# A change to a kernel

A Trainium2 kernel in raw Bass. Each change is traced through the code before it is run; then its result is given, and at the end why.

## The inputs

From the reference program:

~~~python
D_MODEL = 1024
BATCH = 1
SEQ = 512
DEPTH = 2
GRID_W = 64
CTX_LEN = 256
N_EVEN = (DEPTH + 1) // 2
N_ODD = DEPTH // 2
MLA_HEADS = 8
MLA_Q_RANK = 384
MLA_KV_RANK = 256
MLA_NOPE = 64
MLA_ROPE = 32
MLA_V = 64
MLA_QK = MLA_NOPE + MLA_ROPE
GQA_HEADS = 8
GQA_KV_HEADS = 2
GQA_DIM = 64
EVEN_SPLITS = (MLA_Q_RANK, MLA_KV_RANK, MLA_ROPE, GQA_HEADS * GQA_DIM,
               GQA_KV_HEADS * GQA_DIM, GQA_KV_HEADS * GQA_DIM)
EVEN_IN = sum(EVEN_SPLITS)
EVEN_MIX = MLA_HEADS * MLA_V + GQA_HEADS * GQA_DIM
MLSTM_HEADS = 8
MLSTM_QK = 64
MLSTM_V = 128
MLSTM_CONV = 3
MLSTM_CHUNK = 64
ODD_SPLITS = (2 * MLSTM_HEADS * MLSTM_QK, MLSTM_HEADS * MLSTM_V, MLSTM_HEADS * MLSTM_V, 4 * MLSTM_HEADS)
ODD_IN = sum(ODD_SPLITS)
D_FF = 2816
FFN_CONV = 3
Q_BLOCK = 128
ROPE_THETA = 10000.0
EPS = 1e-6
DEPTH_2 = 1
CHUNK = 64
HEAD_DIM = 64
A_HEADS = 4
A_LEFT_CHUNKS = 8
A_BAND = (A_LEFT_CHUNKS + 1) * CHUNK
REL_CLIP = 128
B_HEADS = 4
IDX_HEADS = 4
IDX_DIM = 64
TOPK_MAX = 256
def setup_inputs(seed=0):
    out = dict(first_inputs(seed))
    for name, value in second_inputs(seed + 1).items():
        if name != "x":
            out[name + "_2"] = value
    return out
def setup_inputs(seed=0):
    import zlib
    import numpy as np
    out = dict(_drawn_inputs(seed))
    spreads = {}
    factors = {'norm1_g': 3.468,
     'ffn_conv_b': 6.473,
     'mla_qa_g': 8.0,
     'mla_kva_g': 8.0,
     'mla_q_g': 8.0,
     'mla_k_g': 8.0,
     'gqa_q_g': 8.0,
     'gqa_k_g': 8.0,
     'ml_conv_b': 6.783,
     'ml_out_g': 4.331,
     'g_mix_2': 3.97,
     'qk_gain_a_2': 8.0,
     'rel_bias_2': 8.0,
     'qk_gain_b_2': 8.0,
     'g_idx_k_2': 7.298,
     'conv_b_2': 3.386,
     'lru_ba_2': 36.422,
     'lru_bx_2': 25.45,
     'b_gate_2': 22.596,
     'g_ffn_2': 4.125}
    for name, (base, spread) in spreads.items():
        noise = np.random.default_rng([zlib.crc32(name.encode()), seed]).standard_normal(out[name].shape)
        drawn = base * np.exp(spread * noise) if base else spread * noise
        out[name] = __import__('jax').numpy.asarray(drawn.astype(out[name].dtype))
    for name, factor in factors.items():
        out[name] = (out[name] * factor).astype(out[name].dtype)
    return out
~~~

## The kernel

This version passes the check below. Parts that the changes do not touch are left out, as marked.

~~~python
from contextlib import ExitStack, contextmanager
import numpy as np
import concourse.bass as bass
from concourse import mybir
F32 = mybir.dt.float32
F32R = mybir.dt.float32r
BF16 = mybir.dt.bfloat16
ALU = mybir.AluOpType
ACT = mybir.ActivationFunctionType
AX = mybir.AxisListType
P = 128
D, KD = 1024, 8
# ... lines 13 to 17 left out
EPS = 1e-6
# ... lines 19 to 37 left out
        self.sem, self.base = sem, 0
class Chain:
    def __init__(self, engine, count):
        self.engine, self.count, self.n, self.turn = engine, count, 0, None
    def step(self, instruction):
        instruction.then_inc(self.count.sem, 1)
        self.n += 1
    def sync(self):
        if self.turn is None:
            self.engine.wait_ge(self.count.sem, self.count.base + self.n)
        else:
            i, per = self.turn
            self.engine.wait_ge(self.count.sem, i * per + (self.count.base + self.n))
# ... lines 51 to 85 left out
        sem = lambda name: Count(stack.enter_context(nc.semaphore(name)))
        self.sb = lambda name, shape: stack.enter_context(nc.sbuf_tensor(name, shape, F32))
# ... lines 88 to 125 left out
        self.act_d = sem("act_d")
# ... lines 127 to 132 left out
        self.pool_a = sem("pool_a")
# ... lines 134 to 163 left out
        self.pool_chain = sem("pool_chain")
# ... lines 165 to 177 left out
        self.eps = self.sb("eps", [P, 1])
        self.root = self.sb("root", [P, 1])
# ... lines 180 to 222 left out
    def split_fresh_low(self, dve, on=None):
# ... lines 224 to 236 left out
        at = slice(half * floats // 2, half * floats // 2 + floats // 2)
# ... lines 238 to 264 left out
        at = slice(block * P, block * P + min(P, cols))
# ... lines 266 to 269 left out
        at = slice(t * P, t * P + P)
# ... lines 271 to 277 left out
        at = slice(block * P, block * P + P)
# ... lines 279 to 294 left out
        at = lambda block, rows: slice(block * P, block * P + rows)
# ... lines 296 to 322 left out
        at = 3584 if tokens == LAT else 512
        return self.psum[:, at:at + LAT]
    def v(self, name, k=0, n=1, rows=P):
        at, _ = VEC[name]
# ... lines 327 to 343 left out
        at = lo
# ... lines 345 to 377 left out
    filled, summed, turned = K.pe_a, K.pe_b, K.pe_c
    silu_ready, copied, squared, rooted = K.act_a, K.act_b, K.act_c, K.act_d
# ... lines 380 to 500 left out
    bias = K.v(f"ada_b{layer}", at, n)
# ... lines 502 to 507 left out
    def __init__(self, K, tokens, gain, scale, shift, y, inverted=False):
        self.K, self.parts, self.gain, self.scale, self.shift, self.y = K, spans(tokens), gain, scale, shift, y
# ... lines 510 to 520 left out
        K = self.K
# ... lines 522 to 531 left out
        K = self.K
# ... lines 533 to 539 left out
        K = self.K
# ... lines 541 to 556 left out
    def dve(self, dve, chain, between=None):
        K, nc = self.K, self.K.nc
# ... lines 559 to 605 left out
def project_stage(K, names, tokens, blocks, store, norm=None):
# ... lines 607 to 663 left out
        self.K, self.rows, self.junk, self.at = K, rows, junk, at
# ... lines 665 to 674 left out
        K, nc = self.K, self.K.nc
# ... lines 676 to 691 left out
        K, nc = self.K, self.K.nc
# ... lines 693 to 699 left out
class Modulation:
    def __init__(self, K, c_rows, junk, sums):
        self.K, self.c_rows, self.junk, self.sums = K, c_rows, junk, sums
# ... lines 703 to 708 left out
    def chunk(self, dve, g):
        K, nc = self.K, self.K.nc
        chain = Chain(dve, K.dve_chain)
# ... lines 712 to 714 left out
        for m, (j, row) in enumerate(blocks):
            col = 48 * row + 2 * c + j
            op = nc.vector.scalar_tensor_tensor(self.junk[:], K.ring[:, g % RING, j * D:j * D + D], 1.0,
                                                self.c_rows[:, row, :], ALU.mult, ALU.mult,
                                                accum_out=self.sums[:, col:col + 1])
# ... lines 720 to 726 left out
        K, nc = self.K, self.K.nc
        dve.wait_ge(K.w_used.sem, last + 1)
        chain = Chain(dve, K.dve_chain)
# ... lines 730 to 733 left out
class Squares:
    def __init__(self, K, sq, tokens, gather, spare):
        self.spare = spare[:, 768:]
        self.K, self.sq, self.tokens, self.gather = K, sq, tokens, gather
        self.pieces = spans(tokens) if tokens > LAT else [(0, CTX), (CTX, LAT)]
        self.squared, self.added, self.summed = K.sq_squared, K.sq_added, K.sq_summed
        self.rooted, self.inverted, self.tail_done = K.sq_rooted, K.sq_inverted, K.tail_lat
        self.columns = (K.psum[:, 3072:3076], K.psum[:, 3584:3586])
    def add_columns(self, a, e, buffer, start, stop):
        K = self.K
# ... lines 744 to 757 left out
        K, nc = self.K, self.K.nc
# ... lines 759 to 771 left out
        K, nc = self.K, self.K.nc
# ... lines 773 to 787 left out
    def act_end(self, act):
        K, nc = self.K, self.K.nc
        before = 0 if self.gather else KD - 1
        for n, (a, e) in ((1, (0, 4)), (2, (4, 6))) if self.tokens > LAT else ((2, (0, 4)),):
            act.wait_ge(self.summed.sem, self.summed.base + before + n)
            nc.scalar.activation(K.rcol[:, a:e], self.columns[n - 1 if self.tokens > LAT else 0], ACT.Sqrt, bias=K.eps[:],
                                 scale=1.0 / D).then_inc(self.rooted.sem, 1)
# ... lines 795 to 802 left out
        K = self.K
# ... lines 804 to 814 left out
        self.K, self.name, self.high, self.low, self.kt, self.tokens = K, name, high, low, kt, tokens
# ... lines 816 to 821 left out
        self.squares = Squares(K, sq, tokens, True, self.out(KD - 2)) if stats else None
# ... lines 823 to 825 left out
        K, nc = self.K, self.K.nc
# ... lines 827 to 842 left out
        K, nc = self.K, self.K.nc
# ... lines 844 to 853 left out
        K, nc, b = self.K, self.K.nc, KD - 1
# ... lines 855 to 865 left out
        K, nc = self.K, self.K.nc
# ... lines 867 to 899 left out
def ffn_stage(K, layer, part, tokens, high, low, out_gate, norm=None, beside=None, left=None):
    nc = K.nc
    name = f"w_up{layer}_{part}"
    first, kt, at = K.first(name), HIDDEN_PARTS[layer][part], sum(HIDDEN_PARTS[layer][:part])
# ... lines 904 to 906 left out
    K.begin_split([name, down_name], ahead=not last)
# ... lines 908 to 913 left out
    one = lambda ap: ap.rearrange("p o t -> p (o t)")
    mixed = beside is not None
# ... lines 916 to 922 left out
    with ExitStack() as stack:
# ... lines 924 to 953 left out
        def _(act):
# ... lines 955 to 959 left out
            def body(i, s, split=True):
# ... lines 961 to 967 left out
                if conv:
                    middle = K.vec[:, bass.ds(i * RING + (VEC[f"fcw{layer}"][0] + KF + at + s), 1)]
                    bias = K.vec[:, bass.ds(i * RING + (VEC[f"fcb{layer}"][0] + at + s), 1)]
                    nc.scalar.activation(g, ps[:, 0:tokens], ACT.Identity, bias=bias,
                                         scale=middle).then_inc(tap_ready.sem, 1)
# ... lines 973 to 1065 left out
def residual_split_stage(K, name, high, low, kt, per, tokens, gate, raw=None, ahead=True, stats=True,
# ... lines 1067 to 1081 left out
    with K.temp("sq", [P, 2, tokens]) as sq, nc.Block() as block:
        squares = Squares(K, sq, tokens, beside is None, K.pairs[(KD - 2) % pairs]) if stats else None
# ... lines 1084 to 1241 left out
def ffn(K, layer, tokens, gate, gain, scale=None, shift=None):
# ... lines 1243 to 1256 left out
def heads_stage(K, names, tiles, tokens, tables, rot, norm=None):
# ... lines 1258 to 1274 left out
    with ExitStack() as stack:
        sb = lambda name, shape: stack.enter_context(K.temp(name, shape))
# ... lines 1277 to 1331 left out
        def _(act):
            norm.act(act)
            for j in range(n + 1):
# ... lines 1335 to 1353 left out
                if j >= 1 and normal[j - 1]:
# ... lines 1355 to 1358 left out
                    nc.scalar.activation(std[0:r, 0:tokens], stat[0:r, 0:tokens], ACT.Sqrt,
                                         bias=K.eps[0:r], scale=t["scale"]).then_inc(std_ready.sem, 1)
# ... lines 1361 to 1423 left out
def token_major_stage(K, names, jobs, ones=None, ahead=True):
# ... lines 1425 to 1477 left out
def attention_stage(K, turns, steps_of, stage_q=None, stage_steps=0, stage_on_dve=False):
    nc = K.nc
    scored, transposed, summed = K.pe_a, K.pe_b, K.pe_c
    maxed, copied, out_ready, biased = K.dve_a, K.dve_b, K.dve_c, K.dve_d
    exped, staged = K.act_a, K.pool_a
# ... lines 1483 to 1487 left out
    with ExitStack() as stack:
        sb = lambda name, shape: stack.enter_context(K.temp(name, shape))
# ... lines 1490 to 1511 left out
        def _(pe):
            def body(i):
# ... lines 1514 to 1516 left out
                for m in range(n + 2):
# ... lines 1518 to 1523 left out
                    if m >= 2:
# ... lines 1525 to 1531 left out
                        mm.then_inc(summed.sem, 1)
# ... lines 1533 to 1540 left out
        def _(act):
            def body(i):
                for m, s in enumerate(steps_of(i)):
# ... lines 1544 to 1546 left out
                    nc.scalar.activation(prob[:, m % 2, 0:s["nk"]], src, ACT.Exp, bias=stats[:, 0, m % 4:m % 4 + 1],
                                         accum_out=stats[:, 1, m % 4:m % 4 + 1]).then_inc(exped.sem, 1)
            loop(act, body)
        @block.vector
        def _(dve):
# ... lines 1552 to 1554 left out
            def body(i):
                if stage_on_dve:
                    dve.wait_ge(scored.sem, i * n + (scored.base + 1))
                    stage_q(nc.vector, chain, i).then_inc(staged.sem, 1)
                steps = steps_of(i)
                for m in range(n + 2):
# ... lines 1561 to 1567 left out
                            chain.step(nc.vector.tensor_tensor(to, src, s["bias"], ALU.add))
# ... lines 1569 to 1577 left out
                    if m >= 2:
                        j = m - 2
                        dve.wait_ge(summed.sem, i * n + (summed.base + j + 1))
# ... lines 1581 to 1598 left out
def attend_stage(K, qT, kT, gqT, gkT, val, mixT, ident_r, c_high, c_low, row_lat):
# ... lines 1600 to 1606 left out
    data = lambda u: (slice(64 * (u % 2), 64 * (u % 2) + 64) if gqa(u) else slice(0, 96))
# ... lines 1608 to 1615 left out
    staged = lambda u: sum(1 + new_keys(w) for w in range(u + 1))
# ... lines 1617 to 1626 left out
    with ExitStack() as stack:
# ... lines 1628 to 1633 left out
        junk = stack.enter_context(K.temp("junk_row", [P, D], BF16))
# ... lines 1635 to 1642 left out
        def _(pe):
            def peak_piece(u, n):
                b, r = u % 2, full(u) if u > 0 else data(u)
                if n == 0:
                    pe.wait_ge(highs.sem, highs.base + staged(u))
# ... lines 1648 to 1713 left out
        def _(act):
# ... lines 1715 to 1725 left out
            for u in range(UNITS):
                for s in range(STEPS):
# ... lines 1728 to 1731 left out
                    nc.scalar.activation(prob[:, g % 3, :], scores(g), ACT.Exp).then_inc(exped.sem, 1)
# ... lines 1733 to 1800 left out
        def _(pool):
# ... lines 1802 to 1807 left out
            for u in range(UNITS):
# ... lines 1809 to 1819 left out
                pool.wait_ge(highs.sem, highs.base + staged(u))
# ... lines 1821 to 1832 left out
        self.K, self.inv, self.mixT = K, inv, mixT
# ... lines 1834 to 1888 left out
def front_stage(K, h_norm, c_high, c_low, low):
    nc = K.nc
    first = K.first("w_att_in")
    raw_done, summed, spread = K.pe_a, K.pe_b, K.pe_c
    act_read, high_done, rooted = K.act_a, K.act_b, K.act_c
    dve_read, consumed, inverted = K.dve_a, K.dve_b, K.dve_c
    added, rotated = K.pool_a, K.pool_b
# ... lines 1896 to 1906 left out
    with ExitStack() as stack:
# ... lines 1908 to 1919 left out
        def _(pe):
            def sum_heads(g):
# ... lines 1922 to 1927 left out
                mm.then_inc(summed.sem, 1)
# ... lines 1929 to 1959 left out
        def _(act):
            h_norm.act(act)
            squares = 0
            for b in range(BLOCKS_IN):
# ... lines 1964 to 1970 left out
                elif b in cpart:
                    nc.scalar.activation(c_high[:, cpart[b], :], raw, ACT.Identity,
                                         scale=gains[cpart[b]]).then_inc(high_done.sem, 1)
                if b in (6, 9):
                    op = nc.scalar.activation(csq[:, 0 if b == 6 else 1, :], raw, ACT.Square)
                elif b <= 4 or b in cpart:
                    if 2 <= squares <= 6:
                        act.wait_ge(summed.sem, summed.base + squares - 1)
                    elif squares == 7:
                        act.wait_ge(added.sem, added.base + 1)
# ... lines 1981 to 1985 left out
                if b == 5:
                    act.wait_ge(summed.sem, summed.base + 5)
                    nc.scalar.activation(rg, stat[:, 0:ALL], ACT.Sqrt, bias=K.eps[:],
                                         scale=1.0 / 64).then_inc(rooted.sem, 1)
        @block.vector
        def _(dve):
# ... lines 1992 to 2015 left out
            for b in range(BLOCKS_IN):
                if b % 2 == 0 and b >= 2:
                    K.split_low(dve, first + b // 2 + 1)
                if b == 6:
                    dve.wait_ge(rooted.sem, rooted.base + 1)
# ... lines 2021 to 2035 left out
        def _(pool):
# ... lines 2037 to 2046 left out
            for n, b in enumerate((7, 8, 10)):
                pool.wait_ge(act_read.sem, act_read.base + b + 1)
                if n == 1:
                    pool.wait_ge(added.sem, added.base + 1)
                to = csq[:, n // 2, :]
                nc.gpsimd.tensor_tensor(to, to, sq[:, (5 + n) % 2, :], ALU.add).then_inc(added.sem, 1)
# ... lines 2053 to 2058 left out
def latent_stage(K, qT, kT, c_high, c_low, low, val, ident_r):
    nc = K.nc
    fq, fk, fv = K.first("w_q"), K.first("w_kn"), K.first("w_va")
    raw_done, summed, spread, valued = K.pe_a, K.pe_b, K.pe_c, K.pe_d
    read, squared, rooted, kr_ready, act_valued = K.act_a, K.act_b, K.act_c, K.act_d, K.act_e
# ... lines 2064 to 2079 left out
    with ExitStack() as stack:
# ... lines 2081 to 2092 left out
        def _(pe):
            def side_free(uses):
                pe.wait_ge(consumed.sem, consumed.base + uses)
            def raw(j):
                if j >= 2:
                    pe.wait_ge(squared.sem, squared.base + (j - 1 if j < 8 else j))
# ... lines 2099 to 2103 left out
            def add_sums(lhs, rhs, start=False, stop=False):
                for a, e in spans(ALL):
                    mm = nc.tensor.matmul(stat[:, a:e], lhs, rhs[:, a:e], start=start, stop=stop)
                mm.then_inc(summed.sem, 1)
            def sums(j):
                n = j if j < 6 else j + 1
                pe.wait_ge(squared.sem, squared.base + n + 1)
# ... lines 2111 to 2128 left out
            def values(t):
                if t < 2:
                    pe.wait_ge(squared.sem, squared.base + 10 + t)
# ... lines 2132 to 2167 left out
            pe.wait_ge(rooted.sem, rooted.base + 2)
            add_sums(sel_ckv, csq[:, 1, :], start=True)
            pe.wait_ge(squared.sem, squared.base + 7)
# ... lines 2171 to 2206 left out
        def _(act):
            def root(to, of, scale, bias):
                nc.scalar.activation(to, of, ACT.Sqrt, bias=bias[:], scale=scale).then_inc(rooted.sem, 1)
            def square(n, of):
                if n >= 2:
                    act.wait_ge(summed.sem, summed.base + (n if n < 8 else n + 1))
                nc.scalar.activation(sq[:, n % 2, :], of, ACT.Square).then_inc(squared.sem, 1)
# ... lines 2214 to 2238 left out
            act.wait_ge(squared.sem, squared.base + 7)
            nc.scalar.activation(low[:, 5, :], low[:, 5, :], ACT.Identity, scale=K.v("mkr_g")).then_inc(kr_ready.sem, 1)
# ... lines 2241 to 2243 left out
            act.wait_ge(summed.sem, summed.base + 7)
            root(inv_q, stat[:, 0:ALL], 1.0 / 96, K.eps2)
            take(7)
            act.wait_ge(spread.sem, spread.base + 5)
            root(rkv[:], side[:, 0:6], 1.0 / CTX, K.eps)
# ... lines 2249 to 2254 left out
            act.wait_ge(summed.sem, summed.base + 13)
            root(inv_k, stat[:, 0:ALL], 1.0 / 96, K.eps2)
            for t in range(0, 6, 2):
                act.wait_ge(valued.sem, valued.base + t + 1)
                act.wait_ge(inverted.sem, inverted.base + 2)
                nc.scalar.activation(into(t), outof(t), ACT.Identity, scale=rkv[:, t:t + 1]).then_inc(act_valued.sem, 1)
# ... lines 2261 to 2268 left out
        def _(dve):
# ... lines 2270 to 2295 left out
            dve.wait_ge(rooted.sem, rooted.base + 1)
# ... lines 2297 to 2302 left out
            dve.wait_ge(rooted.sem, rooted.base + 2)
            nc.vector.reciprocal(inv_q, inv_q).then_inc(inverted.sem, 1)
            sines(2)
            dve.wait_ge(rooted.sem, rooted.base + 3)
# ... lines 2307 to 2314 left out
            dve.wait_ge(rooted.sem, rooted.base + 4)
# ... lines 2316 to 2341 left out
    for c, n in ((raw_done, 10), (summed, 13), (spread, 13), (valued, 7), (read, 10), (squared, 11), (rooted, 4),
# ... lines 2343 to 2347 left out
        sb = lambda name, shape: outer.enter_context(K.temp(name, shape))
# ... lines 2349 to 2372 left out
def layer0(K):
    mix0(K)
    ffn(K, 0, ALL, 5, K.v("norm2_0", 0, 8), scale=4, shift=3)
QK_ORDER = [4, 5, 6, 7, 0, 1, 2, 3]
def gate_conv_stage(K, qT, kT, keysT, floorT, top, norm):
# ... lines 2378 to 2380 left out
    tap, silu, soft_ready, floor_ready = K.act_a, K.act_b, K.act_c, K.act_d
# ... lines 2382 to 2390 left out
    with ExitStack() as stack:
        sb = lambda name, shape: stack.enter_context(K.temp(name, shape))
# ... lines 2393 to 2421 left out
        def _(act):
            chain = Chain(act, K.act_chain)
            def middle_tap(p):
# ... lines 2425 to 2428 left out
                nc.scalar.activation(buf[:, p % 2, 0:n], product_of(p)[:, 0:n], ACT.Identity,
                                     bias=K.vec[:, cb + b:cb + b + 1],
                                     scale=K.vec[:, cw + 8 + b:cw + 9 + b]).then_inc(tap.sem, 1)
# ... lines 2432 to 2442 left out
            chain.step(nc.scalar.activation(soft[:], soft[:], ACT.Exp, scale=-1.0))
            chain.sync()
            nc.scalar.activation(soft[:], soft[:], ACT.Ln, bias=K.ones[0:R, 0:1]).then_inc(soft_ready.sem, 1)
# ... lines 2446 to 2452 left out
            nc.scalar.activation(soft[:, 0:LAT], gx[:, 0:LAT], ACT.Exp, scale=-1.0).then_inc(floor_ready.sem, 1)
# ... lines 2454 to 2529 left out
HEADS = 8
def heads_of(K):
    return K.rinv[:, 0:LAT].rearrange("p (t c) -> p t c", t=4)
def mlstm_stage(K, qT, kT, keysT, floorT, top, val, sig, yT):
    nc = K.nc
    spread, scored, summed, turned = K.pe_a, K.pe_b, K.pe_c, K.pe_d
# ... lines 2536 to 2541 stand in the diff
    beyond = lambda s, d: (0, LAT) if s >= 4 else (((s + 1) * P, LAT) if d == 0 else (0, s * P))
    scores = lambda g: K.psum[:, 512 * (g % 2):512 * (g % 2) + 512]
    tops = lambda d, a, e: K.psum[:, 1024 + 512 * d + a:1024 + 512 * d + e]
    sums = lambda d, t: (2048 + 512 * d + 129 * t) if t < 3 else (3072 + 129 * d)
    turns = K.psum[:, 3584:4096]
    hs = lambda t: K.xT[:, t // 2, LAT + P * (t % 2):LAT + P * (t % 2) + P]
    with ExitStack() as stack:
        sb = lambda name, shape: stack.enter_context(K.temp(name, shape))
        half = lambda name, shape: stack.enter_context(K.temp(name, shape, F32R))
        kS, qS, qL = half("kS", [P, 2, ALL]), half("qS", [P, 2, LAT]), half("qL", [P, 2, LAT])
        own = lambda h: slice(64 * (h % 2), 64 * (h % 2) + 64)
        other = lambda h: own(h + 1)
# ... lines 2554 to 2559 stand in the diff
        weight = lambda h, d, s, a, e: prob[:, h % 2, d, s * LAT + a:s * LAT + e]
        corners = lambda h: prob[:, h % 2, :, 0:4 * (LAT + P)].rearrange("p d (s t) -> p d s t", s=4)[:, :, :, 0:P]
        @block.sync
        def _(sp):
            sp.dma_start(causal[:], K.d["causal"]).then_inc(K.loaded.sem, 16)
# ... lines 2565 to 2570 stand in the diff
                b, r, o = h % 2, own(h), other(h)
                if h >= 2:
                    pool.wait_ge(scored.sem, scored.base + JOBS * (h - 1))
                chain.step(nc.gpsimd.tensor_copy(qS[r, b, :], qT[r, h // 2, :]))
                chain.step(nc.gpsimd.tensor_copy(kS[r, b, :], kT[r, h // 2, :]))
                nc.gpsimd.tensor_copy(qS[o, b, :], qT[r, h // 2, :])
                chain.sync()
                for to in (r, o):
# ... lines 2579 to 2584 stand in the diff
            def spread_tops(h):
                if h == 0:
                    pe.wait_ge(staged.sem, staged.base + 1)
                else:
                    pe.wait_ge(weighed.sem, weighed.base + JOBS * h)
# ... lines 2590 to 2594 left out
            def score(h, j):
                g, s = JOBS * h + j, order[j]
                if j == 0 and h == 0:
                    pe.wait_ge(K.head_low.sem, K.head_low.base + 1)
                elif j == 0:
                    pe.wait_ge(staged.sem, staged.base + h + 1)
                if g >= 2:
                    pe.wait_ge(mixed.sem, mixed.base + g - 1)
                b, keys = h % 2, slice(s * P, s * P + P)
# ... lines 2604 to 2609 stand in the diff
                if h > 0:
# ... lines 2611 to 2623 stand in the diff
                    pe.wait_ge(out_ready.sem, out_ready.base + h)
                for t in range(4):
                    mm = nc.tensor.transpose(turns[:, t * P:t * P + P], hn[:, t, :], K.ident[:])
                mm.then_inc(turned.sem, 1)
            spread_tops(0)
            for h in range(HEADS + 1):
                now, one_back, two_back = h < HEADS, 1 <= h <= HEADS, h >= 2
                if now:
                    score(h, 0)
                    score(h, 1)
                if h == HEADS:
                    pe.wait_ge(out_ready.sem, out_ready.base + h - 2)
# ... lines 2636 to 2654 stand in the diff
        def _(act):
            def weigh(h, j):
                s = order[j]
                if j == 0:
                    act.wait_ge(diag_ready.sem, diag_ready.base + h + 1)
                for d in range(2):
                    lo, hi = beyond(s, d)
                    if hi > lo:
                        col = 32 * d + h
                        op = nc.scalar.activation(weight(h, d, s, lo, hi), tops(d, lo, hi), ACT.Exp,
                                                  bias=keysT[:, s, col:col + 1], scale=-1.0)
                op.then_inc(weighed.sem, 1)
            def weigh_corners(h):
                nc.scalar.activation(corners(h), corners(h), ACT.Exp, scale=-1.0)
            def read_first(h):
                act.wait_ge(den_ready.sem, den_ready.base + h + 1)
# ... lines 2671 to 2685 stand in the diff
            for h in range(-1, HEADS):
                ahead, back = h + 1 < HEADS, h >= 1
                if back:
                    read_first(h - 1)
                if ahead:
                    weigh(h + 1, 0)
                    weigh(h + 1, 1)
                    weigh_corners(h + 1)
# ... lines 2694 to 2700 stand in the diff
            chain = Chain(dve, K.dve_chain)
            def mix(h, j):
                g, s = JOBS * h + j, order[j]
                dve.wait_ge(scored.sem, scored.base + g + 1)
                dve.wait_ge(weighed.sem, weighed.base + g + 1)
# ... lines 2706 to 2709 left out
                op.then_inc(mixed.sem, 1)
            def open_corners(h):
                dve.wait_ge(spread.sem, spread.base + h + 1)
                if h >= 2:
                    dve.wait_ge(summed.sem, summed.base + 3 * (h - 1))
# ... lines 2715 to 2721 left out
            def divisors(h):
                dve.wait_ge(summed.sem, summed.base + 3 * h + 3)
# ... lines 2724 to 2737 left out
            def add_second(h):
                for t in range(4):
                    dve.wait_ge(first_read.sem, first_read.base + 4 * h + t + 1)
                    nc.vector.scalar_tensor_tensor(hs(t), K.psum[:, sums(1, t):sums(1, t) + P], den[:, 1, t:t + 1],
                                                   hs(t), ALU.mult, ALU.add).then_inc(added.sem, 1)
            def norm_heads(h):
                dve.wait_ge(rooted.sem, rooted.base + h + 1)
                if h > 0:
                    dve.wait_ge(turned.sem, turned.base + h)
                nc.vector.tensor_tensor(hn.rearrange("p (k u) c -> p k u c", k=2),
                                        K.xT[:, 0:2, LAT:ALL].rearrange("p k (u c) -> p k u c", u=2),
                                        ss[:].rearrange("p (k u) -> p k u", k=2).unsqueeze(3).broadcast_to([P, 2, 2, P]),
# ... lines 2750 to 2764 left out
            for h in range(HEADS + 1):
                now, one_back, two_back = h < HEADS, 1 <= h < HEADS, h >= 2
                if now:
                    mix(h, 0)
                    mix(h, 1)
                    for j in range(2, JOBS):
# ... lines 2771 to 2773 left out
                if one_back:
                    divisors(h - 1)
                if h + 1 < HEADS:
                    open_corners(h + 1)
                if one_back:
                    add_second(h - 1)
                if two_back:
                    put_out(h - 2)
# ... lines 2782 to 2788 stand in the diff
class LastHead:
    def __init__(self, K, floorT, sig, yT, hn, junk, den, ss):
        self.K, self.floorT, self.sig, self.yT, self.hn, self.junk, self.den, self.ss = K, floorT, sig, yT, hn, junk, den, ss
        self.summed = K.pe_c.base
# ... lines 2793 to 2796 left out
        at = (2048 + 512 * d + 129 * t) if t < 3 else (3072 + 129 * d)
# ... lines 2798 to 2801 left out
        K = self.K
# ... lines 2803 to 2807 left out
    def act(self, act, n):
        K, nc = self.K, self.K.nc
        if n == 1:
            act.wait_ge(K.last_divided.sem, K.last_divided.base + 1)
            for t in range(4):
                nc.scalar.activation(self.tokens(t), self.sums(0, t), ACT.Identity,
                                     scale=self.den[:, 0, t:t + 1]).then_inc(K.last_read.sem, 1)
        if n in (2, 3):
            chain = Chain(act, K.act_chain)
            for t in (0, 1) if n == 2 else (2, 3):
                act.wait_ge(K.last_added.sem, K.last_added.base + t + 1)
                chain.step(nc.scalar.activation(self.junk, self.tokens(t), ACT.Square, accum_out=self.ss[:, t:t + 1]))
                chain.sync()
            if n == 3:
                nc.scalar.activation(self.ss, self.ss, ACT.Sqrt, bias=K.eps[:], scale=1.0 / P).then_inc(K.last_rooted.sem, 1)
# ... lines 2823 to 2825 left out
    def dve(self, dve, chain, n):
        K, nc, den, ss, h = self.K, self.K.nc, self.den, self.ss, HEADS - 1
        if n == 0:
            dve.wait_ge(K.pe_c.sem, self.summed)
# ... lines 2830 to 2846 left out
        if n == 3:
            dve.wait_ge(K.last_rooted.sem, K.last_rooted.base + 1)
            chain.step(nc.vector.reciprocal(ss, ss))
            chain.sync()
            nc.vector.tensor_tensor(self.hn.rearrange("p (k u) c -> p k u c", k=2),
                                    K.xT[:, 0:2, LAT:ALL].rearrange("p k (u c) -> p k u c", u=2),
                                    ss.rearrange("p (k u) -> p k u", k=2).unsqueeze(3).broadcast_to([P, 2, 2, P]),
# ... lines 2854 to 2861 left out
def mix1(K):
    nc = K.nc
    with ExitStack() as outer:
        sb = lambda name, shape: outer.enter_context(K.temp(name, shape))
# ... lines 2866 to 2880 left out
        with K.temp("yT", [P, KD, LAT]) as yT:
            mlstm_stage(K, qT, kT, keysT, floorT, top, val, sig, yT)
            with K.split_weights(), K.activations(LAT), K.arena(val), \
                    K.temp("junk", [P, P]) as junk, K.temp("den", [P, 2, 4]) as den, K.temp("ss", [P, 4]) as ss:
                residual_split_stage(K, "w_ml_out", K.h_high, K.h_low, KD, 2, LAT, 2, raw=lambda k: yT[:, k, :],
                                     ahead=False, order=list(range(KD)),
                                     last=LastHead(K, floorT, sig, yT, heads_of(K), junk, den, ss))
def layer1(K):
    at = VEC["ada_b0"][0]
    K.mod = K.vec[:, at:at + 96].rearrange("p (j n) -> p n j", j=2)
    mix1(K)
    ffn(K, 1, LAT, 5, K.v("norm2_1", 0, 8), scale=4, shift=3)
TOPK = 128
TAKEN = -3e38
def values_stage(K, hd, iwT, iw, pen, rel, best, qpad, rl, val, cc):
# ... lines 2896 to 2899 left out
    weights_ready, added = K.dve_a, K.dve_b
# ... lines 2901 to 2907 left out
    with nc.Block() as block:
# ... lines 2909 to 2940 left out
        def _(act):
            K.split_fresh_high(act)
            K.split_high(act, gv + 1)
            for n in range(C + 8):
# ... lines 2945 to 2948 left out
                if n < V:
                    nk = P * (dots[n][0] + 1)
                    if n >= 2:
                        act.wait_ge(added.sem, added.base + n - 1)
# ... lines 2953 to 2955 left out
                else:
                    if n == C:
                        act.wait_ge(added.sem, added.base + V)
# ... lines 2959 to 2961 left out
        def _(dve):
# ... lines 2963 to 2970 left out
            for n, (t, h) in enumerate(dots):
                nk = P * (t + 1)
                score = pen[:, t, :]
                dve.wait_ge(taken.sem, taken.base + n + 1)
                w = iw[:, t, h:h + 1]
                if n % 4 == 0:
                    op = nc.vector.tensor_scalar(score[:, 0:nk], rl[:, n % 2, 0:nk], w, None, ALU.mult)
                else:
                    op = nc.vector.scalar_tensor_tensor(score[:, 0:nk], rl[:, n % 2, 0:nk], w, score[:, 0:nk],
                                                        ALU.mult, ALU.add)
                op.then_inc(added.sem, 1)
                dve.wait_ge(added.sem, added.base + n + 1)
                if n % 4 == 3:
                    chain.step(nc.vector.memset(score[0:64, nk - 64:nk], -BIG))
# ... lines 2985 to 3010 left out
    for c, n in ((weights_turned, 1), (done, C + 8), (taken, C + 8), (weights_ready, 1), (added, V)):
        c.base += n
def select_keys(K, dve, chain, pen, best):
    nc = K.nc
    for t in range(1, 4):
        nk = P * (t + 1)
        score = pen[:, t, 0:nk]
        for _ in range(TOPK // 8):
            chain.step(nc.vector.max(best[:], score))
            chain.sync()
            chain.step(nc.vector.match_replace(score, best[:], score, TAKEN))
            chain.sync()
        chain.step(nc.vector.tensor_scalar(score, score, TAKEN / 2, -BIG, ALU.is_gt, ALU.mult))
MERGE_ORDER = [0, 1, 2, 4, 5, 3, 6, 8, 9, 7, 10, 12, 13, 11, 14, 15]
def merge_stage(K, hd, cc, high, low):
# ... lines 3026 to 3030 left out
    gated, high_ready, rates_in, curves, rooted = K.act_a, K.act_b, K.act_c, K.act_d, K.act_e
# ... lines 3032 to 3051 left out
    root = lambda t: bank(4 + t) if t < 3 else K.rinv[:, 0:LAT]
    with ExitStack() as stack:
        sb = lambda name, shape: stack.enter_context(K.temp(name, shape))
# ... lines 3055 to 3113 left out
        def _(act):
# ... lines 3115 to 3117 left out
            def take_gate(n):
# ... lines 3119 to 3124 left out
                nc.scalar.activation(sg(n), gate_bank(n), ACT.Sigmoid,
                                     bias=K.v("b_gate", 8 * c + f)).then_inc(gated.sem, 1)
# ... lines 3127 to 3132 left out
            def rates(t):
                act.wait_ge(lru_done.sem, lru_done.base + t + 1)
                nc.scalar.activation(cx(t), rate_bank(t, 0), ACT.Sigmoid, bias=K.v("ba", t))
                nc.scalar.activation(into(t), halves(rate_bank(t, 1)), ACT.Sigmoid, bias=K.v("bx", t)).then_inc(
                    rates_in.sem, 1)
            def bend_curve(t):
                act.wait_ge(inner.sem, inner.base + t + 1)
                nc.scalar.activation(bends(t), bends(t), ACT.Sigmoid, scale=2 * 0.7978845608028654).then_inc(
# ... lines 3141 to 3150 left out
            nc.scalar.activation(soft[:], soft[:], ACT.Ln, bias=K.ones[:, 0:1]).then_inc(soft_ready.sem, 1)
# ... lines 3152 to 3163 left out
            for t in range(4):
# ... lines 3165 to 3168 left out
                nc.scalar.activation(cx(t), cx(t), ACT.Exp, scale=rate[:, 1, t:t + 1]).then_inc(curves.sem, 1)
# ... lines 3170 to 3173 left out
            for t in range(4):
                act.wait_ge(radic.sem, radic.base + t + 1)
                nc.scalar.activation(root(t), root(t), ACT.Sqrt).then_inc(rooted.sem, 1)
# ... lines 3177 to 3235 left out
        def _(dve):
# ... lines 3237 to 3263 left out
            for t in range(4):
                dve.wait_ge(curves.sem, curves.base + t + 1)
                nc.vector.scalar_tensor_tensor(root(t), u[:, t, :], 1.0, root(t), ALU.add, ALU.mult).then_inc(radic.sem, 1)
            dve.wait_ge(scaled.sem, scaled.base + 4)
            for t in range(4):
                dve.wait_ge(rooted.sem, rooted.base + t + 1)
# ... lines 3270 to 3274 left out
                nc.vector.tensor_tensor(cc[:, t, :], root(t), cy(t), ALU.mult).then_inc(y_ready.sem, 1)
# ... lines 3276 to 3311 left out
        self.K, self.out, self.part = K, cc[:, KD - 1, :], hd[:, 10, :]
# ... lines 3313 to 3333 left out
def mix2(K):
    nc = K.nc
    with K.activations(LAT), ExitStack() as outer:
        sb = lambda name, shape: outer.enter_context(K.temp(name, shape))
# ... lines 3338 to 3344 left out
        with ExitStack() as inner:
# ... lines 3346 to 3365 left out
            def steps(_):
                out = []
                for t in range(4):
                    nk = P * (t + 1)
                    for h in range(8):
                        kind, hh = h // 4, h % 4
                        out.append(dict(
                            q=qpad[:, h, t * P:t * P + P], keys=[(0, hd[:, 4 * kind + 2 + hh // 2, 0:nk])], nk=nk,
                            bias=rel[:, hh, LAT - nk:LAT] if kind == 0 else pen[:, t, 0:nk],
# ... lines 3375 to 3387 left out
def store_stage(K, tokens=LAT):
# ... lines 3389 to 3395 left out
        K = Kernel(nc, arrays, stack)
# ... lines 3397 to 3409 left out
        both = np.stack([left.reshape(k, n // P, P), right.reshape(k, n // P, P)], 2)
        return pack(both.reshape(k, 2 * n), 256)
    def put_ffn(layer, up, down):
        at = 0
# ... lines 3414 to 3470 left out
        at = [slice(P * i, P * i + P) for i in (f, f + 1)]
# ... lines 3472 to 3478 left out
        at, n = VEC[name]
# ... lines 3480 to 3525 left out
    two, four = zeros(P, 136), zeros(P, 132)
# ... lines 3527 to 3582 left out
~~~

## The check

Each version is built for the chip and then run in the instruction-level simulator with its race detector on. The run must end, and the outputs must be finite and agree with the reference within bounds. A version can fail by a data race, a semaphore race, a deadlock, NaN or inf, wrong values, a read of memory that it has not written, or a refusal by the build. The simulator fills memory that was never written with NaN and refuses most reads of bytes that still belong to an earlier tile. The race detector takes semaphore waits and drains, with what follows from them, as order. Queue order serves between TensorE's matmuls and transposes, except in the row-tile case below; on another engine it does not order a compute instruction's write after an earlier compute instruction's read, whatever the distance. It also counts as data races, when nothing orders them, two engines on one PSUM bank and 32-partition quadrant, reads included; two matmuls from different row tiles of one tiling mode into one bank and quadrant; and two Pool instructions in which different Q7 cores both read or both write the same 16 partitions, the cores being counted from each operand's start partition. A wait on an engine's compute instruction covers its earlier compute instructions. Most reads of SBUF or PSUM bytes last written under another tensor's name are refused, padding included.

## Change 1, to the kernel above

~~~diff
--- before.py
+++ after.py
@@ -2536,6 +2536,7 @@
     weighed, rooted, first_read = K.act_a, K.act_b, K.act_c
     mixed, den_ready, added, normed, diag_ready = K.dve_a, K.dve_b, K.dve_c, K.dve_d, K.dve_e
     out_ready, staged = K.tail_lat, K.pool_a
+    squared = K.act_d
     order = [4, 5, 0, 1, 2, 3]
     JOBS = len(order)
     span = lambda s, d: (0, LAT) if s >= 4 else ((s * P, LAT) if d == 0 else (0, s * P + P))
@@ -2554,6 +2555,7 @@
         prob = sb("prob", [P, 2, 2, 6 * LAT])
         hn, junk = heads_of(K), sb("junk", [P, P])
         den, ss = sb("den", [P, 2, 4]), sb("ss", [P, 4])
+        squares, exponent = sb("squares", [P, 4]), sb("exponent", [P, 4])
         causal = sb("causal", [P, 2, P])
         both = stack.enter_context(K.temp("both", [P, 64], F32R))
         block = stack.enter_context(nc.Block())
@@ -2565,6 +2567,15 @@
         @block.gpsimd
         def _(pool):
             chain = Chain(pool, K.pool_chain)
+            def root(h):
+                pool.wait_ge(squared.sem, squared.base + h + 1)
+                pool.wait_ge(staged.sem, staged.base + min(h + 3, HEADS))
+                chain.step(nc.gpsimd.tensor_scalar(ss[:], squares[:], 1.0 / P, EPS, ALU.mult, ALU.add))
+                chain.sync()
+                nc.gpsimd.tensor_tensor(ss[:], ss[:], exponent[:], ALU.pow).then_inc(rooted.sem, 1)
+                pool.wait_ge(rooted.sem, rooted.base + h + 1)
+            chain.step(nc.gpsimd.memset(exponent[:], -0.5))
+            chain.sync()
             nc.gpsimd.tensor_copy(both[0:64, :], K.ident[0:64, 0:64])
             nc.gpsimd.tensor_copy(both[64:P, :], K.ident[64:P, 64:P]).then_inc(staged.sem, 1)
             for h in range(1, HEADS):
@@ -2579,6 +2590,9 @@
                     nc.gpsimd.tensor_tensor(qL[to, b, :], qT[r, h // 2, :], qS[r, b, :].bitcast(F32), ALU.subtract)
                 nc.gpsimd.tensor_tensor(kS[o, b, :], kT[r, h // 2, :], kS[r, b, :].bitcast(F32),
                                         ALU.subtract).then_inc(staged.sem, 1)
+                if h >= 2:
+                    root(h - 2)
+            root(HEADS - 2)
             chain.close()
         @block.tensor
         def _(pe):
@@ -2604,6 +2618,7 @@
                 nc.tensor.matmul(scores(g), kS[:, b, keys], qS[:, b, :], start=True, stop=False)
                 nc.tensor.matmul(scores(g), kS[:, b, keys], qL[:, b, :],
                                  start=False, stop=True).then_inc(scored.sem, 1)
+            GROUPS = (((0, 0), (0, 1), (0, 2)), ((1, 0),), ((1, 1),), ((1, 2),), ((0, 3), (1, 3)))
             def weighted_sums(h, n):
                 if n == 0:
                     pe.wait_ge(mixed.sem, mixed.base + JOBS * h + JOBS)
@@ -2611,13 +2626,14 @@
                     if n == 0:
                         pe.wait_ge(first_read.sem, first_read.base + 4 * h - 1)
                     else:
-                        pe.wait_ge(added.sem, added.base + 4 * h - (1 if n == 1 else 0))
-                for d, t in (((0, 0), (0, 1), (0, 2)), ((1, 0), (1, 1), (1, 2)), ((0, 3), (1, 3)))[n]:
+                        pe.wait_ge(added.sem, added.base + 4 * h - (1 if n <= 3 else 0))
+                for d, t in GROUPS[n]:
                     keys = [4, 5] + (list(range(t + 1)) if d == 0 else list(range(t, 4)))
                     for m, s in enumerate(keys):
                         mm = nc.tensor.matmul(K.psum[:, sums(d, t):sums(d, t) + 129], weight(h, d, s, t * P, t * P + P),
                                               val[:, s, h, :], start=m == 0, stop=m == len(keys) - 1)
-                mm.then_inc(summed.sem, 1)
+                if n in (0, 3, 4):
+                    mm.then_inc(summed.sem, 1)
             def turn(h):
                 pe.wait_ge(normed.sem, normed.base + h + 1)
                 if h > 0:
@@ -2636,19 +2652,23 @@
                     K.keep_busy(turns, 8)
                 if one_back:
                     weighted_sums(h - 1, 0)
+                    weighted_sums(h - 1, 1)
                 if now:
                     score(h, 2)
                 if one_back:
-                    weighted_sums(h - 1, 1)
+                    weighted_sums(h - 1, 2)
                 if now:
                     score(h, 3)
+                if one_back:
+                    weighted_sums(h - 1, 3)
+                if now:
+                    score(h, 4)
                 if h + 1 < HEADS:
                     spread_tops(h + 1)
                 if now:
-                    score(h, 4)
                     score(h, 5)
                 if one_back:
-                    weighted_sums(h - 1, 2)
+                    weighted_sums(h - 1, 4)
                 if two_back:
                     turn(h - 2)
         @block.scalar
@@ -2671,15 +2691,16 @@
                 for t in range(4):
                     nc.scalar.activation(hs(t), K.psum[:, sums(0, t):sums(0, t) + P], ACT.Identity,
                                          scale=den[:, 0, t:t + 1]).then_inc(first_read.sem, 1)
-            def root(h):
+            def square(h):
                 chain = Chain(act, K.act_chain)
                 for t in range(4):
                     act.wait_ge(added.sem, added.base + 4 * h + t + 1)
-                    chain.step(nc.scalar.activation(junk[:], hs(t), ACT.Square, accum_out=ss[:, t:t + 1]))
-                    chain.sync()
-                chain.step(nc.scalar.activation(ss[:], ss[:], ACT.Ln, bias=K.eps[:], scale=1.0 / P))
-                chain.sync()
-                nc.scalar.activation(ss[:], ss[:], ACT.Exp, scale=-0.5).then_inc(rooted.sem, 1)
+                    if t > 0:
+                        chain.sync()
+                    op = nc.scalar.activation(junk[:], hs(t), ACT.Square, accum_out=squares[:, t:t + 1])
+                    if t < 3:
+                        chain.step(op)
+                op.then_inc(squared.sem, 1)
                 chain.close()
             nc.scalar.activation(qS[own(0), 0, :], qT[own(0), 0, :], ACT.Copy).then_inc(K.head_high.sem, 1)
             nc.scalar.activation(kS[own(0), 0, :], kT[own(0), 0, :], ACT.Copy).then_inc(K.head_high.sem, 1)
@@ -2694,7 +2715,7 @@
                     for j in range(2, JOBS):
                         weigh(h + 1, j)
                 if back:
-                    root(h - 1)
+                    square(h - 1)
             nc.scalar.activation(K.root[:], K.eps[:], ACT.Sqrt)
         @block.vector
         def _(dve):
@@ -2782,7 +2803,7 @@
             chain.close()
     K.loaded.base += 16
     for c, n in ((spread, HEADS), (scored, JOBS * HEADS), (summed, 3 * HEADS), (turned, HEADS - 1),
-                 (weighed, JOBS * HEADS), (rooted, HEADS - 1), (first_read, 4 * HEADS - 4), (mixed, JOBS * HEADS),
+                 (weighed, JOBS * HEADS), (rooted, HEADS - 1), (squared, HEADS - 1), (first_read, 4 * HEADS - 4), (mixed, JOBS * HEADS),
                  (den_ready, HEADS - 1), (added, 4 * HEADS - 4), (normed, HEADS - 1), (diag_ready, HEADS),
                  (out_ready, HEADS - 1), (staged, HEADS), (K.head_high, 2), (K.head_low, 1)):
         c.base += n
~~~

### Trace

1. Hunks in order.
 - `squared = K.act_d` is a new name for an existing semaphore.
 - `squares` and `exponent` are new [P, 4] fp32 temps, 32 bytes per partition.
 - Pool gains `root(h)`, a memset of `exponent`, and a call after each staging with h >= 2, plus `root(HEADS - 2)`.
 - PE: `GROUPS` has five entries, banks 4, 5, 5, 5, 6. The wait constant becomes `1 if n <= 3`. `summed` rises only for n in (0, 3, 4). The order of `score(h, 4)` and `spread_tops(h + 1)` changes.
 - ACT: `root` becomes `square`, which writes `squares` and increments `squared`. The Ln and Exp go.
 - The base update gains `(squared, HEADS - 1)`.

2. Does `summed` still total three per head? Head 0 gives 1 after n=0, 2 after n=3 and 3 after n=4. Head 7 ends at 24, and the base adds `3 * HEADS` = 24. `divisors(h)` waits for 3h+3, the last increment of its head. `open_corners(h)` waits for 3(h-1), which covers heads up to h-2. `LastHead` takes `K.pe_c.base` afterwards, which is unchanged. The counts agree.

3. PSUM reuse. `sums(0, 0..2)` is in floats 2048..2434, bank 4. `sums(1, 0..2)` is in 2560..2946, bank 5. Both t=3 blocks start at 3072 and 3201, bank 6. For head h > 0, n = 1, 2 and 3 wait `added` 4h-1, meaning `add_second(h-1)` is done for t = 0, 1, 2, the only bank 5 reads there. The divisor reads come earlier on DVE. n=4 waits 4h, whose t=3 add had itself waited for `first_read` 4h, so ACT is out of bank 6. n=0 waits `first_read` 4h-1, so ACT has finished t=0..2 in bank 4. With the old expression n=2 would have meant bank 6; the new one gives it 4h-1 and bank 5, which is right. Each block's `start=True` follows the full chain of the preceding block, so clearing bits of the bank harms no open sum.

4. Could the new PE order lock? In iteration h, `weighted_sums(h-1, 1)` now precedes `score(h, 2)` and waits for `added` 4(h-1)-1. That is `add_second(h-2)`, in DVE iteration h-1. That iteration needs `summed` 3(h-1) and `spread` h+1, both produced in PE iteration h-1, and ACT `read_first(h-2)`. None needs PE iteration h. For h=1 no wait applies. `score(h, 4)` waits `mixed` 6h+3, i.e. `mix(h, 2)`, which needs `scored` 6h+3 (already issued) and head h's weights, made in ACT iteration h-1. `spread_tops(h+1)` waits `weighed` 6(h+1), the same ACT iteration. Iteration 8 scores nothing: after a wait on `out_ready` and filler matmuls it has only sums and a turn. No cycle there.

5. Pool against the others. Staging gives `staged` 1, then h+1 after head h. `root(h-2)` waits min(h+1, 8): at h=2, 3; at h=7, 8; the final `root(6)` asks min(9, 8) = 8, already there. Roots run for 0..5 in the loop and then 6, seven in all, matching `rooted`'s base of 7. `square(h-1)` runs for h = 1..7, seven, matching `squared`.

6. Can `root(h-2)` hold up staging too long? At Pool h=2, `root(0)` needs `squared` 1: ACT iteration 1, needing `added` 4, from DVE iteration 1, needing `summed` 3 from PE iteration 1. Staging of head 3 comes next and PE wants it only in iteration 3. A middle trip, Pool h=4: `root(2)` needs DVE iteration 3's `add_second(2)`; that iteration's `norm_heads(1)` needs `rooted` 2, made after staging 3, which waited `scored` 12. PE iteration 3 needs `staged` 4, before `root(1)`. Last: `root(6)` needs DVE iteration 7 and feeds `norm_heads(6)` in iteration 8. It progresses.

7. Where does `norm_heads` sit? The call is in lines left out. The printed lines still pin it: `hs(t)` is single, `read_first(h-1)` overwrites it behind `den_ready` alone, and `divisors(h-1)` precedes it on DVE, so `norm_heads(h-2)` must lie before `divisors(h-1)` for the starting version to be free of a race.

8. Reuse of `squares`: ACT `square(h)` writes it while Pool `root(h-1)` reads? `square(h)` waits `added` 4h+1, from `add_second(h)` in DVE iteration h+1, after `norm_heads(h-1)`, which waited `rooted` h. The pow that increments it comes after the synced tensor_scalar. Ordered. Reuse of `ss`: Pool `root(h)` waits `squared` h+1, hence `added` 4h+4, hence the DVE read of `ss` in `norm_heads(h-1)`.

9. `junk` in ACT: t=0 has no chain sync, and the preceding head's t=3 is not a chain step. That same path (`added` back to `rooted` h back to `squared` h) covers the t=3 write. Within a head, t=1, 2, 3 sync on 1, 2, 3 steps. ACT's overwrite of `hs` in `read_first(h)` waits `den_ready` h+1, after `norm_heads(h-1)` and so after `squared` h. This is the job that the removed `chain.sync()` after t=3 on ACT used to do, and it is kept.

10. Pool core assignment. Staging operands start at 0 or 64 over 64 partitions, so cores 0-3 serve both halves; the new ops span 128, where cores 4-7 serve 64..127. Different cores on the same partitions therefore need order. The Trainium skill's GPSIMD page says consecutive Pool instructions are no barrier between cores. Before the root stands the `staged` wait, whose increment is on the last staging instruction. After it stands `pool.wait_ge(rooted.sem, rooted.base + h + 1)`. Inside it, `chain.sync()` separates the in-place pair. The memset is a chain step followed by a sync before the two `both` copies. All four boundaries are closed, and the added steps only lengthen a cumulative chain whose syncs read `self.n`.

11. Legality and values. `squares`, `ss` and `exponent` are SBUF fp32, so Pool touches no PSUM. Whether Pool's tensor_tensor takes `ALU.pow` the Trainium skill does not say; it is a residual risk with the build. `squares` is written in all four columns before `root`, `exponent` in full. The result is (sum/128 + 1e-6)^-0.5, equal to Exp(-0.5·Ln(...)) with a positive base. `EPS` is the module constant 1e-6.

12. Semaphore ownership: `rooted` (`act_b`) is now raised only by Pool in this block and `squared` only by ACT; each wait has one source. Could `act_d` clash with earlier use as `floor_ready`? Its base is carried, and the new base adds 7.

13. Weighing: no fault was found. The riskiest new accesses are Pool's 128-partition ops amid half-partition staging, closed by the `staged` wait and the closing `rooted` wait, and ACT's unsynced t=0 `junk` write, closed through `added`. What remains is acceptance of the pow on Pool and the hidden `norm_heads` line. The forecast is that the version passes.

Verdict before the run: it passes the check (chance of passing: 84 in 100).

### Result

The version passed the check. It also gave the right result on a Trainium2 chip.

## Why change 1 passed

A near version failed with a data race:

~~~text
RaceCondition: Serialization hazard (Pool instruction with Q7 core 4 writing SBUF partitions 64-79 then Pool instruction with Q7 core 0 writing SBUF partitions 64-79): the earlier instruction is Pool instruction #82 and engine Pool is only synchronized with Pool instructions through #81 when the current instruction issues; two Q7 cores both reading, or both writing, the same 16 SBUF partitions at the same time can corrupt data and hang the Pool engine (seen on trn2 hardware). Make the Pool engine wait for the earlier instruction's completion before it issues the current one.
Earlier instruction:
[cut]
~~~

From that version to this one:

~~~diff
--- before.py
+++ after.py
@@ -2570,8 +2570,11 @@
             def root(h):
                 pool.wait_ge(squared.sem, squared.base + h + 1)
+                pool.wait_ge(staged.sem, staged.base + min(h + 3, HEADS))
                 chain.step(nc.gpsimd.tensor_scalar(ss[:], squares[:], 1.0 / P, EPS, ALU.mult, ALU.add))
                 chain.sync()
                 nc.gpsimd.tensor_tensor(ss[:], ss[:], exponent[:], ALU.pow).then_inc(rooted.sem, 1)
+                pool.wait_ge(rooted.sem, rooted.base + h + 1)
             chain.step(nc.gpsimd.memset(exponent[:], -0.5))
+            chain.sync()
             nc.gpsimd.tensor_copy(both[0:64, :], K.ident[0:64, 0:64])
             nc.gpsimd.tensor_copy(both[64:P, :], K.ident[64:P, 64:P]).then_inc(staged.sem, 1)
~~~

The change could most easily break in the order of Pool instructions. Staging operands start at partition 0 or 64 over 64 partitions, so Q7 cores 0-3 serve both halves. `exponent`, `squares` and `ss` start at 0 over 128 partitions, so core 4 serves 64-79.

The near version lacks three lines. Its message has core 4 writing 64-79 and then core 0 writing the same partitions. Two pairs, among others, fit the cores and partitions it names. One is `memset(exponent[:], -0.5)` followed by the copy to `both[64:P, :]`, likely the reported pair because it comes first in this block. Another is the pow into `ss` in `root(0)`, then staging of head 3, whose first copy writes `qS[r, b, :]` from partition 64. There only the first instruction of `root` had been synced.

`chain.sync()` closes the first pair and `pool.wait_ge(rooted.sem, rooted.base + h + 1)` the second. The added `staged` wait closes the reverse direction, staging on core 0 and then `tensor_scalar` on core 4, which this message does not show. A version lacking only one of the three is not run.

The rule is the message's: two Q7 cores both writing the same 16 partitions need a completion wait. The Trainium skill's GPSIMD page adds that consecutive Pool instructions are no barrier.

The trace in hindsight. The forecast was right. Step 10 decided it: it derives the differing cores and closes the memset, entry and exit boundaries with the very lines that the near version lacks, and the inner one with the `chain.sync()` that both versions have. Recounted: `staged` reaches h+1 after head h, `root` runs for 0 to 6, seven times, and `squared` rises seven times. Step 7 inferred the place of `norm_heads`, whose call is in lines left out, from the printed lines, and steps 8 and 9 lean on it; the clean detector run supports that. Step 11 left open whether Pool's `tensor_tensor` takes `ALU.pow`; the build and the right result on the chip settle it for this use.

To carry over. When full-partition Pool instructions are put among Pool instructions whose operands start at partition 64, compute the Q7 cores from each operand's start and check for a completion wait on every side, the setup memset included.
